# A change to a kernel

A Trainium2 kernel in raw Bass. Each change is traced through the code before it is run; then its result is given, and at the end why.

## The inputs

From the reference program:

~~~python
D_MODEL = 1024
BATCH = 1
SEQ = 256
DEPTH = 2
N_A = DEPTH // 2
N_B = DEPTH - N_A
N_DENSE = (DEPTH + 1) // 2
N_MOE = DEPTH // 2
GLA_HEADS = 4
GLA_DK = D_MODEL // 2 // GLA_HEADS
GLA_DV = D_MODEL // GLA_HEADS
GLA_QK = GLA_HEADS * GLA_DK
GLA_V = GLA_HEADS * GLA_DV
GLA_GATE_RANK = 16
GLA_GATE_NORM = 16.0
GLA_CHUNK = 64
GLA_IN = 2 * GLA_QK + GLA_V + GLA_GATE_RANK + GLA_V
SB_HEADS = 8
SB_HEAD_DIM = D_MODEL // SB_HEADS
SB_BLOCK = 128
FFN_DIM = 2816
N_EXPERTS = 8
TOP_K = 2
EXPERT_DIM = 3584
RMS_EPS = 1e-6
HEAD_DIM = 64
A_HEADS = 16
A_WIDTH = A_HEADS * HEAD_DIM
DILATED_PAIRS = ((128, 1), (512, 4), (2048, 16))
B_HEADS = D_MODEL // (2 * HEAD_DIM)
B_QK_WIDTH = 2 * B_HEADS * HEAD_DIM
B_V_DIM = 2 * HEAD_DIM
B_WIDTH = B_HEADS * B_V_DIM
IN_WIDTHS = (A_WIDTH, A_WIDTH, A_WIDTH, A_WIDTH,
             B_QK_WIDTH, B_QK_WIDTH, B_WIDTH, B_WIDTH,
             D_MODEL, D_MODEL)
IN_TOTAL = sum(IN_WIDTHS)
ROPE_THETA = 500000.0
ROPE_DIM = HEAD_DIM // 4
def setup_inputs(seed=0):
    out = dict(first_inputs(seed))
    for name, value in second_inputs(seed + 1).items():
        if name != "x":
            out[name + "_2"] = value
    return out
def setup_inputs(seed=0):
    import zlib
    import numpy as np
    out = dict(_drawn_inputs(seed))
    spreads = {}
    factors = {'norm_w_2': 3.996, 'lambda_k1_2': 3.127, 'subln_w_2': 8.0}
    for name, (base, spread) in spreads.items():
        noise = np.random.default_rng([zlib.crc32(name.encode()), seed]).standard_normal(out[name].shape)
        drawn = base * np.exp(spread * noise) if base else spread * noise
        out[name] = jnp.asarray(drawn.astype(out[name].dtype))
    for name, factor in factors.items():
        out[name] = (out[name] * factor).astype(out[name].dtype)
    return out
~~~

## The kernel

This version passes the check below. Parts that the changes do not touch are left out, as marked.

~~~python
import math
from contextlib import ExitStack, nullcontext
import concourse.bass as bass
from concourse import mybir
F32 = mybir.dt.float32
F32R = mybir.dt.float32r
I32 = mybir.dt.int32
ALU = mybir.AluOpType
ACT = mybir.ActivationFunctionType
AX = mybir.AxisListType.X
P = 128
D = 1024
S = 256
TT = S // P
KC = D // P
# ... lines 16 to 25 left out
FC = 256
# ... lines 27 to 29 left out
A_H, A_HD = 16, 64
B_H, B_HD = 8, 64
NEG = -1e30
SLOT = 4 * 512
SPLIT = 3
# ... lines 35 to 40 left out
G_HEAD = G_BGATE + GLA_H
# ... lines 42 to 59 left out
        self.sem = ctx.enter_context(nc.semaphore(name))
        self.base = 0
    def at(self, n):
        return self.base + n
    def close(self, n):
        self.base += n
# ... lines 66 to 77 left out
    def close(self, **counts):
        for name, n in counts.items():
            self.of[name].close(n)
# ... lines 81 to 90 left out
        self.last = {}
# ... lines 92 to 110 left out
        self.last[name] = n
# ... lines 112 to 117 left out
        (dst, src), = self.parts.pop(0)[0]
# ... lines 119 to 131 left out
    def round_tile(self, act, place, memory, landed, value, before, first_half=None):
# ... lines 133 to 167 left out
def build(nc, I, out, stop=None, cap=CAP):
    with ExitStack() as ctx:
        K = Core()
        K.nc, K.I, K.ctx, K.cap = nc, I, ctx, cap
        K.block = ctx.enter_context(nc.Block())
        def sb(name, shape, dt=F32):
            return room(ctx, nc, name, shape, dt)
        K.h = sb("h", [P, TT, D])
        K.xT = (sb("xT_high", [P, KC, S], F32R), sb("xT_low", [P, KC, S], F32R))
        K.xn = sb("xn", [P, TT, D])
        K.ring = sb("ring", [P, RING, SLOT])
        high, low = sb("w_high", [P, SPLIT, SLOT], F32R), sb("w_low", [P, SPLIT, SLOT], F32R)
        K.consts = sb("consts_sb", [P, N_CONST])
        K.gains = sb("gains_sb", [P, N_GAINS])
        K.stat, K.sums, K.sums2 = sb("stat", [P, 4, TT]), sb("sums", [P, 2, TT]), sb("sums_again", [P, 2, TT])
        K.rstd, K.rstd1 = sb("rstd", [P, TT]), sb("rstd_first", [P, TT])
        K.bank = [ctx.enter_context(nc.psum_tensor(f"bank{i}", [P, 512], F32)) for i in range(8)]
        K.W = Stream(nc, ctx, "w_", high, low)
        K.s_x00, K.s_x01, K.s_half, K.s_x1, K.s_ident, K.s_consts, K.s_out = (ctx.enter_context(nc.semaphore(n)) for n in ("x_loaded_00", "x_loaded_01", "first_half_landed", "x_loaded_1", "ident_loaded", "consts_loaded", "out_stored"))
        K.mm, K.evac_act, K.evac_dve = (Sem(nc, ctx, n) for n in ("matmul", "evac_act", "evac_dve"))
        K.norm = {n: Sem(nc, ctx, n) for n in ("sumsq", "var", "std", "rstd", "xT_psum", "xT_high", "xT_low", "rowed", "sumsq2", "chain_norm", "std2",
                                               "h_scaled", "scaled_first", "scaled")}
        K.norm["chain"] = K.norm["chain_norm"]
        K.wr = tuple(sb("route_w_" + n, [P, KC, N_EXPERTS], F32R) for n in ("high", "low"))
        K.s_wr_high, K.s_wr_low = (ctx.enter_context(nc.semaphore("route_w_" + n)) for n in ("rounded", "rest"))
        K.gains_twice = sb("gains_twice", [P, KC])
        K.s_twice = ctx.enter_context(nc.semaphore("gains_twice"))
        K.w_router = sb("w_router", [P, KC, N_EXPERTS])
        K.s_router = ctx.enter_context(nc.semaphore("moe_router_loaded"))
        K.s_rows = ctx.enter_context(nc.semaphore("rows_loaded"))
        K.s_rowed = ctx.enter_context(nc.semaphore("rows_times_norm"))
        K.row_of_norm, K.row_last = sb("row_of_norm", [P, D]), sb("row_last", [P, D])
        K.lam_in = sb("lam_in", [P, 2, 4, B_HD])
        K.sems = {}
# ... lines 202 to 206 left out
        K.hy = K.sems
        K.const = lambda name: K.consts[:, C_AT[name][0]:C_AT[name][0] + C_AT[name][1]]
        K.ident = K.const("ident")
        K.slots = [(i, K.ring[:, i, :]) for i in range(RING)]
        before_hybrid = ctx.enter_context(ExitStack())
        wide = room(before_hybrid, nc, "ring_wide", [P, RING_WIDE - RING, SLOT], F32)
        K.slots_wide = K.slots + [(RING + i, wide[:, i, :]) for i in range(RING_WIDE - RING)]
# ... lines 214 to 281 left out
def plan_proj(K, name, n, slots, head=False, given=0):
# ... lines 283 to 290 left out
SB_BLOCKS = ((0, 0), (1, D), (3, 512), (4, D + 512), (2, 2 * D), (5, 2 * D + 512))
def plan_weights(K):
    I, wide = K.I, K.slots_wide
    K.t_gla = plan_proj(K, "gla_in_tiles", 6, wide, True)
    K.t_gla_out = plan_proj(K, "gla_out_tiles", 2, wide, True)
    K.t_ffn = {u: K.W.plan(wide, tile_parts(I["ffn_tiles"][i])) for i, u in enumerate(step_order(FFN_STEPS))}
    K.t_sb = [K.W.plan(wide, tile_parts(I["sb_in_tiles"][2 * SB_BLOCKS[j][0] + half])) for j, half in tile_order(6, True)]
    K.t_sb_out = plan_proj(K, "sb_out_tiles", 2, wide, True)
def wait_all(eng, waits):
    for sem, n in waits:
# ... lines 301 to 304 left out
class Turn:
    def __init__(self, K, targets, banks, ready):
        self.K, self.targets, self.banks, self.ready, self.nt = K, targets, banks, ready, len(targets)
        self.base = {}
# ... lines 309 to 312 left out
    def wait(self, eng, name, n):
        eng.wait_ge(self.K.norm[name].sem, self.base[name] + n)
# ... lines 315 to 320 left out
    def pe(self, pe, n):
        K = self.K
        for t in range(TT):
            pe.wait_ge(*self.ready(n, t))
            transposes(K.nc, K, K.bank[self.banks[n][t]], [K.h[:, t, (4 * n + c) * P:(4 * n + c + 1) * P] for c in range(4)]).then_inc(
                K.norm["xT_psum"].sem, 1)
# ... lines 327 to 330 left out
    def act(self, act, n):
        K = self.K
        for j, (_, dst) in enumerate(self.targets):
            for t in range(TT):
                if j:
                    self.wait(act, "xT_low", self.part(n, j - 1, t))
                else:
                    self.wait(act, "xT_psum", 2 * n + t + 1)
                for c in range(4):
                    last = K.nc.scalar.activation(self.piece(dst[0], n, t, c), K.bank[self.banks[n][t]][:, c * P:(c + 1) * P], ACT.Copy,
                                                  scale=self.gain(j, n, c))
                last.then_inc(K.norm["xT_high"].sem, 1)
    def dve(self, dve, n):
        K = self.K
        for j, (_, dst) in enumerate(self.targets):
            for t in range(TT):
                self.wait(dve, "xT_high", self.part(n, j, t))
                for c in range(4):
                    last = K.nc.vector.scalar_tensor_tensor(out=self.piece(dst[1], n, t, c), in0=K.bank[self.banks[n][t]][:, c * P:(c + 1) * P],
                                                            scalar=self.gain(j, n, c), in1=self.piece(dst[0], n, t, c).bitcast(F32),
                                                            op0=ALU.mult, op1=ALU.subtract)
                last.then_inc(K.norm["xT_low"].sem, 1)
    def squares(self, act, n, scratch=None):
        K = self.K
# ... lines 355 to 366 left out
        self.K.nc.vector.scalar_tensor_tensor(out=self.K.stat[:, 0, :], in0=self.K.sums[:, 0, :], scalar=EPS * D, in1=self.K.sums[:, 1, :],
                                              op0=ALU.add, op1=ALU.add).then_inc(self.K.norm["var"].sem, 1)
# ... lines 369 to 373 left out
        self.K.nc.vector.reciprocal(self.K.rstd[:], self.K.stat[:, 1, :]).then_inc(self.K.norm["rstd"].sem, 1)
# ... lines 375 to 382 left out
        K = self.K
# ... lines 384 to 391 left out
        K = self.K
# ... lines 393 to 397 left out
        K = self.K
        self.wait(dve, "rowed", 2)
        K.nc.vector.tensor_scalar(K.h[:, 1, 0:512], K.h[:, 1, 0:512], K.rstd[:, 1:2], None, ALU.mult).then_inc(K.norm["scaled"].sem, 1)
        K.nc.vector.scalar_tensor_tensor(out=K.h[:, 1, 512:D], in0=K.h[:, 1, 512:D], scalar=K.rstd[:, 1:2], in1=self.row[:, 512:D],
                                         op0=ALU.mult, op1=ALU.mult).then_inc(K.norm["scaled"].sem, 1)
class TurnTwice(Turn):
# ... lines 404 to 411 left out
        K = self.K
# ... lines 413 to 418 left out
        K = self.K
# ... lines 420 to 423 left out
    def inverse(self, dve):
        K, n = self.K, 0
        def then(ins):
            nonlocal n
            n += 1
            ins.then_inc(K.norm["chain"].sem, 1)
            self.wait(dve, "chain", n)
# ... lines 431 to 436 left out
        K.nc.vector.tensor_scalar(K.stat[:, 2, :], K.stat[:, 2, :], 1.0 / D, EPS, ALU.mult, ALU.add).then_inc(K.norm["chain"].sem, 1)
    def root_again(self, act):
        self.wait(act, "chain", 5)
        self.K.nc.scalar.activation(self.K.stat[:, 3, :], self.K.stat[:, 2, :], ACT.Sqrt).then_inc(self.K.norm["std2"].sem, 1)
    def inverse_again(self, dve):
        K = self.K
        self.wait(dve, "std2", 1)
        K.nc.vector.reciprocal(K.stat[:, 3, :], K.stat[:, 3, :]).then_inc(K.norm["chain"].sem, 1)
        self.wait(dve, "chain", 6)
        K.nc.vector.tensor_tensor(K.rstd[:], K.stat[:, 3, :], K.rstd1[:], ALU.mult).then_inc(K.norm["rstd"].sem, 1)
# ... lines 447 to 459 left out
        K = self.K
        for t in range(TT):
            for n in range(2):
                cols = slice(512 * n, 512 * (n + 1))
                K.nc.vector.tensor_scalar(K.h[:, t, cols], K.h[:, t, cols], K.rstd1[:, t:t + 1], None, ALU.mult).then_inc(K.norm["h_scaled"].sem, 1)
# ... lines 465 to 471 stand in the diff
    W.taken += 2 * n
    lhs = lhs if isinstance(lhs, list) else [lhs] * n
    add = dst is None
    if add:
        assert n == 2
        dst = lambda j, t: K.h[:, t, 512 * j:512 * (j + 1)]
    order = tile_order(n, head)
    with nullcontext(K.block) as block:
# ... lines 480 to 483 left out
        def _(pe):
            wait_all(pe, lhs_ready)
            for v, (j, half) in enumerate(order):
                tile = first + v
                for t, evac in enumerate((K.evac_act, K.evac_dve)):
                    if j >= 2 and half == 0:
                        pe.wait_ge(evac.sem, evac.at(j - 1))
                    if head and j < 2:
                        if half == 0 and (j, t) != (0, 0):
                            pe.wait_ge(*head.ready(1, j))
                        head.operand(pe, half, t, target(j))
                    last = block_half(nc, K.bank[(2 * j + t) % 4], lhs[j], W, tile % SPLIT, t, half, pe, tile + 1)
                    if t == 1:
                        last.then_inc(W.used, 1)
                    elif half == 1:
# ... lines 499 to 504 left out
        def _(act):
# ... lines 506 to 508 left out
            for v, (j, half) in enumerate(order):
# ... lines 510 to 517 left out
                if half == 1 and not add:
                    act.wait_ge(K.mm.sem, K.mm.at(j + 1))
                    nc.scalar.activation(dst(j, 0), K.bank[(2 * j) % 4][:], ACT.Copy, scale=K.rstd[:, 0:1]).then_inc(K.evac_act.sem, 1)
                W.prepare(act, "act", first + v + 1 + SPLIT)
        @block.vector
        def _(dve):
# ... lines 524 to 526 left out
            for v, (j, half) in enumerate(order):
                if head and v == 0:
                    head.dve(dve, 1)
                if head and v == 1:
                    head.dve_rest(dve)
# ... lines 532 to 537 stand in the diff
                    if add:
                        dve.wait_ge(K.mm.sem, K.mm.at(j + 1))
                        nc.vector.tensor_tensor(dst(j, 0), K.bank[(2 * j) % 4][:], dst(j, 0), ALU.add).then_inc(K.evac_act.sem, 1)
                    dve.wait_ge(W.used, first + v + 1)
                    b = K.bank[(2 * j + 1) % 4]
                    if add:
                        nc.vector.tensor_tensor(dst(j, 1), b[:], dst(j, 1), ALU.add).then_inc(K.evac_dve.sem, 1)
                    else:
                        nc.vector.tensor_scalar(dst(j, 1), b[:], K.rstd[:, 1:2], None, ALU.mult).then_inc(K.evac_dve.sem, 1)
                W.prepare(dve, "dve", first + v + 1 + SPLIT)
    for s in (K.mm, K.evac_act, K.evac_dve):
        s.close(n)
def added(K):
    base = (K.evac_act.base, K.evac_dve.base)
    return lambda n, t: ((K.evac_dve if t else K.evac_act).sem, base[t] + n + 1)
def block_half(nc, bank, lhs, W, place, t, half, pe, number):
    for k in range(4):
        if t == 0 and k % 2 == 0:
            pe.wait_ge(W.split if k else W.split_first, number)
        kk = 4 * half + k
        last = matmul3(nc, bank[:], tuple(x[:, kk, t * P:(t + 1) * P] for x in lhs), W.operand(place, slice(k * 512, (k + 1) * 512)),
                       start=(kk == 0), stop=(kk == KC - 1))
    return last
def transposes(nc, K, bank, srcs, width=P):
    for j, src in enumerate(srcs):
        last = nc.tensor.transpose(bank[:, j * width:(j + 1) * width], src, K.ident)
    return last
def gla(K, head):
    nc, W, B = K.nc, K.W, K.bank
    first, first_out = K.t_gla[0], K.t_gla_out[0]
    order = tile_order(6, True)
    assert first == W.taken == 0 and first_out == 12
    W.taken += 16
    with ExitStack() as ctx:
# ... lines 572 to 575 left out
        U = sb("gla_u", [P, TT, 2 * GLA_QK + 2 * GLA_V])
        w_lr = sb("gla_w_lr", [P, KC, GLA_RANK])
        w_lr3 = tuple(room(ctx, nc, "gla_w_lr_" + n, [P, KC, GLA_RANK], F32R) for n in ("high", "low"))
# ... lines 579 to 603 left out
        heads = lambda g: (2 * g, 2 * g + 1)
# ... lines 605 to 607 left out
        tail = Turn(K, [(K.gains[:, G_FFN0:G_FFN0 + KC], K.xT)], ((4, 5), (6, 7)),
                    lambda n, t: ((K.evac_dve.sem, in_dve + 6 + n + 1) if t else (K.evac_act.sem, in_act + 6 + n + 1)))
# ... lines 610 to 612 left out
        YT_BANK = {(0, 0): 0, (0, 1): 1, (1, 0): 5, (1, 1): 4}
# ... lines 614 to 620 left out
        with nullcontext(K.block) as block:
# ... lines 622 to 629 left out
            def _(pe):
                def tile_in(tile, t):
                    j, half = order[tile]
                    if j >= 2 and half == 0:
                        evac, base = ((K.evac_act, in_act), (K.evac_dve, in_dve))[t]
# ... lines 635 to 668 left out
                def score(g):
# ... lines 670 to 703 left out
                def tile_out(j, half, t):
                    tile = first_out + tile_order(2, True).index((j, half))
                    pe.wait_ge(ev["merged"], ev.at("merged", out_index(half, t)))
                    if j and half == 0:
                        projected(pe, 5)
                    return block_half(nc, B[2 * j + t], K.xT, W, tile % SPLIT, t, half, pe, tile + 1)
# ... lines 710 to 727 left out
                score(0)
                tile_in(7, 1)
                turn_ke(0)
                score(1)
# ... lines 732 to 747 left out
                tile_in(10, 1)
                tile_in(11, 0)
                turn_y(0, 0)
                turn_y(0, 1)
# ... lines 752 to 760 stand in the diff
                tail.pe(pe, 0)
                tile_out(1, 1, 0).then_inc(ev["out"], 1)
                tile_out(1, 1, 1).then_inc(W.used, 1)
            @block.scalar
            def _(act):
                n = 0
                def then(ins):
                    nonlocal n
                    n += 1
                    ins.then_inc(ev["chain_b"], 1)
# ... lines 771 to 773 left out
                def block_out(j):
                    act.wait_ge(K.mm.sem, K.mm.at(j + 1))
                    nc.scalar.activation(U[:, 0, 512 * j:512 * (j + 1)], B[(2 * j) % 4][:], ACT.Copy, scale=K.rstd[:, 0:1]).then_inc(K.evac_act.sem, 1)
                def ke_out(g):
                    act.wait_ge(ev["turned"], ev.at("turned", g + 1))
                    nc.scalar.activation(kend[:, :, 2 * P * g:2 * P * (g + 1)], pair(B[5 + 2 * g]), ACT.Copy).then_inc(ev["pT"], 1)
                def squares(g, t):
                    act.wait_ge(ev["values"], ev.at("values", out_index(g, t)))
                    for hd in heads(g):
# ... lines 783 to 787 left out
                def silu(g):
                    projected(act, 4 + g)
                    x = U[:, :, 512 * (4 + g):512 * (5 + g)]
                    nc.scalar.activation(x, x, ACT.Silu).then_inc(ev["silu"], 1)
                def y_high(g, t):
                    act.wait_ge(ev["ogT"], ev.at("ogT", out_index(g, t)))
                    act.wait_ge(W.used, 11 + g)
                    for c in range(2):
                        ins = nc.scalar.activation(K.xT[0][:, 4 * g + c:4 * g + 4:2, t * P:(t + 1) * P], quad(B[YT_BANK[g, t]])[:, c:4:2, :], ACT.Copy,
                                                   scale=K.gains[:, G_HEAD + c:G_HEAD + c + 1])
                    ins.then_inc(ev["oT_high"], 1)
# ... lines 799 to 852 left out
            def _(dve):
# ... lines 854 to 864 left out
                def masked(g):
# ... lines 866 to 868 left out
                def next_state(g, n_):
# ... lines 870 to 872 left out
                    for hd in heads(g):
                        kv = pair(B[KV_BANK[g, n_]])[:, hd % 2, :]
                        if n_ == 0:
                            ins = nc.vector.tensor_copy(state[:, 0, hd, :], kv)
                        else:
                            c = n_ * GLA_C + GLA_C - 1
                            ins = nc.vector.scalar_tensor_tensor(out=state[:, n_, hd, :], in0=state[:, n_ - 1, hd, :], scalar=eb[:, hd, c:c + 1],
# ... lines 880 to 892 left out
                def y_low(g, t):
                    dve.wait_ge(ev["oT_high"], ev.at("oT_high", out_index(g, t)))
                    for c in range(2):
                        part = (slice(None), slice(4 * g + c, 4 * g + 4, 2), slice(t * P, (t + 1) * P))
                        ins = nc.vector.scalar_tensor_tensor(out=K.xT[1][part], in0=quad(B[YT_BANK[g, t]])[:, c:4:2, :],
# ... lines 898 to 926 left out
                for g in range(2):
                    bias = K.gains[:, G_BGATE + 2 * g:G_BGATE + 2 * g + 2].unsqueeze(2).broadcast_to([P, 2, S])
                    ins = nc.vector.tensor_tensor(za[:, 2 * g:2 * g + 2, :], pair(B[6 + g]), bias, ALU.add)
# ... lines 930 to 947 left out
                for g in range(2):
                    dve.wait_ge(ev["qk_turned"], ev.at("qk_turned", 2 * g + 2))
                    dve.wait_ge(ev["exp"], ev.at("exp", 2))
# ... lines 951 to 954 left out
                masked(0)
                block_out(3)
                tiles(10)
                masked(1)
# ... lines 959 to 986 left out
        K.mm.close(6)
        K.evac_act.close(8)
        K.evac_dve.close(8)
        ev.close(exp=2, z=1, ln=1, silu=2, values=4, oT_high=4, head_var=2, head_std=2, squared=8, score=2, qk_turned=4, yb=8, out=3,
                 chain=4, chain_b=2, turned=2, pT=2, masked=2, values_out=6, sigmoid=1, merged=4)
    return tail
def ffn(K, head):
    nc, W, B = K.nc, K.W, K.bank
    N, first = FFN_STEPS, W.taken
    W.taken += 3 * N
    number = K.t_ffn
    with ExitStack() as ctx:
# ... lines 999 to 1004 stand in the diff
                    lambda n, t: (f["added"], first_added + 2 * n + t + 1))
        with nullcontext(K.block) as block:
            @block.sync
# ... lines 1008 to 1010 left out
            def _(pe):
                def gate_up(c, half):
                    tile = number["guB" if half else "guA", c]
# ... lines 1014 to 1022 stand in the diff
                            last.then_inc(f["gu"], 1)
                        if (c, half, t) == (0, 0, 0):
                            head.pe(pe, 1)
                def turn(c):
                    pe.wait_ge(f["hid"], f.at("hid", 2 * c + 2))
                    if c >= 2:
                        pe.wait_ge(f["hT"], f.at("hT", c - 1))
                    transposes(nc, K, B[6 + c % 2], [hid[:, c % 2, t, part * P:(part + 1) * P] for part in range(2) for t in range(TT)]).then_inc(f["tp"], 1)
# ... lines 1031 to 1059 left out
            def _(act):
# ... lines 1061 to 1071 left out
                for c in range(N):
# ... lines 1073 to 1075 left out
                    for t in range(TT):
                        if t == 0:
                            act.wait_ge(f["gu"], f.at("gu", c + 1))
                        else:
# ... lines 1080 to 1086 stand in the diff
                high_turned(N - 1)
                W.prepare(act, "act", number["dn", N - 2] + 1 + SPLIT)
                tail.act(act, 0)
                tail.squares(act, 0)
            @block.vector
            def _(dve):
# ... lines 1093 to 1109 left out
                for c in range(N):
                    if c:
                        low_turned(c - 1)
                    W.prepare(dve, "dve", number["guA", c] + 1 + SPLIT)
                    for t in range(TT):
# ... lines 1115 to 1121 stand in the diff
                        W.prepare(dve, "dve", number["dn", c - 1] + 1 + SPLIT)
                low_turned(N - 1)
# ... lines 1124 to 1131 stand in the diff
def stick_breaking(K, head):
    nc, B, W = K.nc, K.bank, K.W
    W3 = 3 * P
    first, first_out = K.t_sb[0], K.t_sb_out[0]
    order, out_order = tile_order(6, True), tile_order(2, True)
    assert first == W.taken and first_out == first + 12
    W.taken += 16
    with ExitStack() as ctx:
# ... lines 1140 to 1143 left out
        lhs = [K.xT, xq, K.xT, xq, K.xT, K.xT]
        dst = lambda j, t: U[:, t, SB_BLOCKS[j][1]:SB_BLOCKS[j][1] + 512]
# ... lines 1146 to 1150 left out
        e = Sems(K, ("turned", "q_out", "k_out", "score", "abs", "expn", "ln", "zp", "keep", "mkeep", "beta", "stay", "logw", "exp", "weights", "values",
                     "oT_high", "oT", "out"))
        SC = SB_HD ** -0.5
        in_act, in_dve = K.evac_act.base, K.evac_dve.base
        tail = Turn(K, [(K.gains[:, G_FFN1:G_FFN1 + KC], K.xT)], ((4, 5), (6, 7)),
                    lambda n, t: ((K.evac_dve.sem, in_dve + 6 + n + 1) if t else (K.evac_act.sem, in_act + 6 + n + 1)))
# ... lines 1157 to 1159 left out
        mask2 = K.const("sbmask").unsqueeze(1).broadcast_to([P, 2, W3])
        def projected(eng, j):
            eng.wait_ge(K.evac_act.sem, in_act + j + 1)
            eng.wait_ge(K.evac_dve.sem, in_dve + j + 1)
        with nullcontext(K.block) as block:
# ... lines 1165 to 1168 left out
            def _(pe):
                def tile_in(v, t):
                    j, half = order[v]
                    if j >= 2 and half == 0:
                        evac, base = ((K.evac_act, in_act), (K.evac_dve, in_dve))[t]
                        pe.wait_ge(evac.sem, base + j - 1)
# ... lines 1175 to 1178 left out
                    last = block_half(nc, B[(2 * j + t) % 4], lhs[j], W, (first + v) % SPLIT, t, half, pe, first + v + 1)
                    if t == 1:
                        last.then_inc(W.used, 1)
                    elif half == 1:
# ... lines 1183 to 1194 left out
                def score(i):
# ... lines 1196 to 1204 left out
                        nc.tensor.matmul(z[:, S:W3], kT[:, h, P:S], qT[:, h, P:S], start=True, stop=True).then_inc(e["score"], 1)
# ... lines 1206 to 1231 left out
                def tile_out(j, half, t):
                    tile = first_out + out_order.index((j, half))
                    pe.wait_ge(e["oT"], e.at("oT", 2 * half + 2))
                    if half == 0:
                        projected(pe, 4 + j)
                    return block_half(nc, B[2 * j + t], oT, W, tile % SPLIT, t, half, pe, tile + 1)
# ... lines 1238 to 1371 left out
                    nc.vector.tensor_copy(kT[:, 2 * i:2 * i + 2, :].rearrange("p h s -> p (h s)"), B[4][:]).then_inc(e["k_out"], 1)
# ... lines 1373 to 1394 left out
                    nc.vector.tensor_tensor(mw[:, i % 2, :, :], beta[:, i % 2, :, :], mask2, ALU.mult).then_inc(e["weights"], 1)
# ... lines 1396 to 1473 left out
        e.close(turned=8, q_out=4, k_out=4, score=8, ln=4, exp=4, values=4, weights=4, oT_high=4, out=3)
    return tail
def next_tile(K, u):
    j, half = tile_order(20, True)[u]
# ... lines 1478 to 1492 left out
    nc, W, B = K.nc, K.W, K.bank
    E, N, PAIRS = N_EXPERTS, MOE_STEPS, N_PAIRS
# ... lines 1495 to 1505 left out
        W.slot = 0
# ... lines 1507 to 1526 left out
        sg = sb("silu", [P, 2, FC])
        hid = sb("hidden", [P, 2, FC])
# ... lines 1529 to 2013 left out
QA, KA, VA, ZA, QB, KB, VB, ZB, GA, GB = range(10)
BEFORE_A, BESIDE_A, BESIDE_B = (QA, KA, VA), (QB, KB, ZA, ZB, VB), (GA, GB)
SECTION_AT = {VA: 0, ZA: 1, QB: 2, KB: 3, ZB: 4, VB: 5, KA: 4, QA: 5}
def plan_hybrid(K, layer):
    blocks = plan_proj(K, f"hy{layer}_tiles", 20, K.slots, True, 0 if layer else SPLIT)
# ... lines 2019 to 2022 left out
class Beside:
# ... lines 2024 to 2029 left out
    def pe(self, pe, v):
        K, W, j, half = self.K, self.K.W, v // 2, v % 2
        for t, evac in enumerate((K.evac_act, K.evac_dve)):
            if half == 0:
                pe.wait_ge(evac.sem, evac.at(j))
            last = block_half(K.nc, self.banks[t], self.lhs[j], W, (self.first + v) % SPLIT, t, half, pe, self.first + v + 1)
            if t == 1:
                last.then_inc(W.used, 1)
            elif half == 1:
                last.then_inc(K.mm.sem, 1)
    def act(self, act, v):
        K, j = self.K, v // 2
        if v % 2:
            act.wait_ge(K.mm.sem, K.mm.at(j + 1))
            K.nc.scalar.activation(self.dst(j, 0), self.banks[0][:], ACT.Copy,
                                   scale=1.0 if j in self.unscaled else K.rstd[:, 0:1]).then_inc(K.evac_act.sem, 1)
        K.W.prepare(act, "act", self.first + v + 1 + SPLIT)
    def dve(self, dve, v):
        K, j = self.K, v // 2
        if v % 2:
            dve.wait_ge(K.W.used, self.first + v + 1)
            if j in self.unscaled:
                last = K.nc.vector.tensor_copy(self.dst(j, 1), self.banks[1][:])
            else:
                last = K.nc.vector.tensor_scalar(self.dst(j, 1), self.banks[1][:], K.rstd[:, 1:2], None, ALU.mult)
            last.then_inc(K.evac_dve.sem, 1)
        K.W.prepare(dve, "dve", self.first + v + 1 + SPLIT)
    def close(self):
        for sem in (self.K.mm, self.K.evac_act, self.K.evac_dve):
            sem.close(self.n)
def rope(nc, vec, chain, x, cos, sin, tmp):
    a, b = x[:, :, :, 0:8], x[:, :, :, 8:16]
    c, s = (r.rearrange("p (t j) -> p t j", t=TT).unsqueeze(2).broadcast_to([P, TT, A_H, 8]) for r in (cos, sin))
    ac, bs, as_, bc = (tmp[:, 256 * i:256 * (i + 1)].rearrange("p (t h j) -> p t h j", t=TT, h=A_H) for i in range(4))
    vec.tensor_tensor(ac, a, c, ALU.mult)
    vec.tensor_tensor(bs, b, s, ALU.mult)
    vec.tensor_tensor(as_, a, s, ALU.mult)
    chain(vec.tensor_tensor(bc, b, c, ALU.mult))
    vec.tensor_tensor(a, ac, bs, ALU.subtract)
    chain(vec.tensor_tensor(b, as_, bc, ALU.add))
def hybrid(K, layer, head):
# ... lines 2071 to 2090 left out
    with ExitStack() as ctx:
# ... lines 2092 to 2094 left out
        U = sb("u", [P, TT, 6 * D], ctx=ctx)
        lam = sb("lam", [P, 8], ctx=ctx)
        hs = sb("headstat", [P, 4, TT * B_H], ctx=ctx)
        ya = tuple(sb(f"yaT_{half}", [P, KC, S], F32R, ctx) for half in ("high", "low"))
        kT, qT = sb("kT", [P, KC, S]), sb("qT", [P, KC, S])
        sc = sb("sc", [P, 2, 2, W3])
# ... lines 2101 to 2104 left out
        den = sb("den", [P, TT, A_H])
        den2 = sb("den2", [P, 2, 2, 2])
        rden = sb("rden", [P, TT, A_H])
        scale2 = sb("scale2", [P, 2, 2, 2])
        lam_in = K.lam_in[:, layer]
        sec = lambda i: U[:, :, SECTION_AT[i] * D:(SECTION_AT[i] + 1) * D]
        E = K.hy
        oT = K.xn[:].rearrange("p t d -> p (t d)").rearrange("p (c s) -> p c s", c=KC)
# ... lines 2113 to 2115 left out
        def section(sections, where=lambda s: s):
            return lambda j, t: sec(where(sections[j // 2]))[:, t, 512 * (j % 2):512 * (j % 2 + 1)]
        def wait(eng, name, n):
            eng.wait_ge(E[name].sem, E[name].at(n))
        def close(**counts):
            for name, n in counts.items():
                E[name].close(n)
        def turn_pair(q, k, g, banks):
            for src, b in ((sec(q), banks[0]), (sec(k), banks[1])):
                transposes(nc, K, B[b], [src[:, t, c * P:(c + 1) * P] for c in (2 * g, 2 * g + 1) for t in range(TT)]).then_inc(E["qk_turned"].sem, 1)
        def take_q(act, dst, g, n, bank):
            wait(act, "qk_turned", 2 * n + 1)
            nc.scalar.activation(dst(2, 2 * g), B[bank][:], ACT.Copy).then_inc(E["q_out"].sem, 1)
        def take_k(dve, dst, g, n, bank):
            wait(dve, "qk_turned", 2 * n + 2)
            nc.vector.tensor_copy(dst(2, 2 * g), B[bank][:]).then_inc(E["k_out"].sem, 1)
        def scores(bank, q, k, c, row):
            q, k = q(1, c)[row:row + 64, :], k(1, c)[row:row + 64, :]
# ... lines 2134 to 2148 stand in the diff
        with nullcontext(K.block) as block:
            @block.sync
            def _(sync):
                W.issue(sync)
            @block.tensor
            def _(pe):
                def two_scores(h):
                    if h % 4 == 0:
                        wait(pe, "q_out", h // 4 + 1)
                        wait(pe, "k_out", h // 4 + 1)
                    if h:
                        wait(pe, "masked", 2 * h)
                    q, k = a_q(1, h // 2), a_k(1, h // 2)
                    for t, cols in PARTS:
                        for m in range(2):
                            rows = slice(64 * m, 64 * m + 64)
                            last = nc.tensor.matmul(B[SCORE_BANK[m]][:, cols], q[rows, t * P:(t + 1) * P], k[rows, 0:(t + 1) * P], start=True, stop=True)
                            if t:
                                last.then_inc(E["score"].sem, 1)
                def turn(h):
                    wait(pe, "weights", h + 1)
                    if h:
                        wait(pe, "pT", h)
                    transposes(nc, K, B[1], [pc[:, h % 2, i * P:(i + 1) * P] for i in range(3)]).then_inc(E["turned"].sem, 1)
# ... lines 2173 to 2180 stand in the diff
                    bank = B[2 + h // 4 % 2]
                    for s_block in range(TT):
                        for m in range(2):
                            v = sec(VA)[:, s_block, (h + m) * 64:(h + m + 1) * 64]
                            rows, at = slice(64 * m, 64 * m + 64), S * (h // 2 % 2)
                            if s_block == 0:
                                nc.tensor.matmul(bank[rows, at:at + S], v, pT[:, m, 0:S], start=True, stop=False, skip_group_check=True)
# ... lines 2188 to 2204 stand in the diff
                    if 0 <= i < A_H and i % 2 == 0:
                        two_scores(i)
                    if 0 <= i - 2 < A_H:
                        turn(i - 2)
                    for g in PAIR_B_AT.get(i, ()):
                        if g == 0:
                            wait(pe, "roped_b", 1)
                            wait(pe, "first_out", 3)
                        elif g == 3:
                            wait(pe, "masked", 2 * A_H)
                        else:
# ... lines 2216 to 2223 stand in the diff
                    for t, cols in PARTS:
                        wait(act, "masked", 2 * h + t + 1)
                        nc.scalar.activation(sc[:, h % 2, 0, cols], sc[:, h % 2, 0, cols], ACT.Exp, bias=nm[:, h % 2, 0, t:t + 1],
                                             scale=-1.0, accum_out=den[:, t, h:h + 1]).then_inc(E["exp"].sem, 1)
                def out(h):
                    wait(act, "turned", h + 1)
# ... lines 2230 to 2232 left out
                for i in range(-1, STEPS_A - 1):
                    if i in PAIR_AT:
                        take_q(act, a_q, PAIR_AT[i], PAIR_AT[i], PAIR_BANKS[PAIR_AT[i]][0])
                    if 0 <= i < A_H:
                        exp(i)
                    if 0 <= i - 2 < A_H:
# ... lines 2239 to 2254 stand in the diff
                    ins.then_inc(E["chain"].sem, 1)
                    E["chain"].close(1)
                    dve.wait_ge(E["chain"].sem, E["chain"].base)
                def mask(h):
                    wait(dve, "score", h + 1)
                    if h >= 2:
                        wait(dve, "weights", h - 1)
                    for t, cols in PARTS:
                        nc.vector.tensor_tensor_reduce(out=sc[:, h % 2, 0, cols], in0=B[SCORE_BANK[h % 2]][:, cols], in1=K.const("dilneg")[:, cols],
                                                       scale=-(A_HD ** -0.5), scalar=3e38, op0=ALU.add, op1=ALU.min,
                                                       accum_out=nm[:, h % 2, 0, t:t + 1]).then_inc(E["masked"].sem, 1)
                def weigh(h):
                    if h >= 2:
                        wait(dve, "turned", h - 1)
                    wait(dve, "exp", 2 * h + 2)
                    chain(nc.vector.reciprocal(rden[:, :, h:h + 1], den[:, :, h:h + 1]))
                    for t, cols in PARTS:
                        ins = nc.vector.tensor_scalar(pc[:, h % 2, cols], sc[:, h % 2, 0, cols], rden[:, t, h:h + 1], None, ALU.mult)
                    ins.then_inc(E["weights"].sem, 1)
# ... lines 2274 to 2284 stand in the diff
                    if 0 <= i < A_H:
                        mask(i)
                    if 0 <= i - 1 < A_H:
                        weigh(i - 1)
# ... lines 2289 to 2292 left out
                    if i == LAM_AT - 1:
                        dve.wait_ge(K.s_rows, 160)
                        for j in range(2):
                            nc.vector.tensor_tensor_reduce(out=lam_in[:, 2 * j, :], in0=lam_in[:, 2 * j, :], in1=lam_in[:, 2 * j + 1, :], scale=1.0,
                                                           scalar=0.0, op0=ALU.mult, op1=ALU.add, accum_out=lam[:, j:j + 1]).then_inc(E["lam_dot"].sem, 1)
                    if i == LAM_AT + 1:
                        wait(dve, "lam_exp", 1)
                        nc.vector.scalar_tensor_tensor(out=lam[:, 4:5], in0=lam[:, 3:4], scalar=-lam_init, in1=lam[:, 2:3],
                                                       op0=ALU.add, op1=ALU.subtract).then_inc(E["lam"].sem, 1)
                    beside.dve(dve, i + 1)
            @block.gpsimd
            def _(pool):
                def chain(ins):
                    ins.then_inc(E["chain_b"].sem, 1)
                    E["chain_b"].close(1)
                    pool.wait_ge(E["chain_b"].sem, E["chain_b"].base)
                pool.wait_ge(K.s_consts, 16)
                heads = lambda i: sec(i).rearrange("p t (h c) -> p t h c", c=B_HD)
                for i in (QB, KB):
                    n = 2 * (BESIDE_A.index(i) + 1)
                    pool.wait_ge(K.evac_act.sem, K.evac_act.at(n))
                    pool.wait_ge(K.evac_dve.sem, K.evac_dve.at(n))
# ... lines 2315 to 2321 stand in the diff
        in_gates = section(BESIDE_B, gates.get)
        proj_a = sec(KB)[:, :, 0:512]
        beside = Beside(K, K.t_beside_b + [K.t_beside_b[-1] + 2], lambda j, t: in_gates(j, t) if j < 4 else proj_a[:, t, :], (B[6], B[7]),
                        [K.xT] * 4 + [ya], (4,))
# ... lines 2326 to 2330 left out
        tile_at = [v * STEPS_B // (2 * beside.n) for v in range(2 * beside.n)]
# ... lines 2332 to 2334 left out
        def weigh_heads(dve, chain, g, std):
            wait(dve, "head_std", std)
            chain(nc.vector.reciprocal(group(3, g), group(2, g)))
            wait(dve, "silu", 0)
            for t in range(TT):
                for h in range(4 * g, 4 * g + 4):
                    o, i = slice(h * P, (h + 1) * P), t * B_H + h
                    ins = nc.vector.scalar_tensor_tensor(out=ob[:, t, o], in0=ob[:, t, o], scalar=hs[:, 3, i:i + 1], in1=sec(ZB)[:, t, o],
                                                         op0=ALU.mult, op1=ALU.mult)
            ins.then_inc(E["yb"].sem, 1)
        with nullcontext(K.block) as block:
# ... lines 2346 to 2349 left out
            def _(pe):
                def score(h):
                    for m in range(2):
                        if h:
                            wait(pe, "masked", 4 * (h - 1) + 2 * m + 2)
                        scores(B[m], b_q, b_k, h, 64 * m).then_inc(E["score"].sem, 1)
                def turn(h):
                    wait(pe, "weights", h + 1)
                    if h:
                        wait(pe, "pT", h)
                    transposes(nc, K, B[2], [pc[:, h % 2, i * P:(i + 1) * P] for i in range(3)]).then_inc(E["turned"].sem, 1)
                def values(h):
# ... lines 2362 to 2364 left out
                    b, v = B[3 + h % 2], sec(VB)[:, :, h * P:(h + 1) * P]
# ... lines 2366 to 2368 left out
                def turn_za(j):
                    if j:
                        wait(pe, "ya", j)
                    transposes(nc, K, B[5], [sec(ZA)[:, t, c * P:(c + 1) * P] for c in (2 * j, 2 * j + 1) for t in range(TT)]).then_inc(E["qk_turned"].sem, 1)
                for name in ("q_out", "k_out", "first_out", "silu"):
# ... lines 2374 to 2388 left out
            def _(act):
                def exp(h):
                    for m in range(2):
                        for t, cols in PARTS:
                            wait(act, "masked", 4 * h + 2 * m + t + 1)
                            nc.scalar.activation(sc[:, h % 2, m, cols], sc[:, h % 2, m, cols], ACT.Exp, bias=nm[:, h % 2, m, t:t + 1],
                                                 scale=-1.0, accum_out=den2[:, h % 2, m, t:t + 1]).then_inc(E["exp"].sem, 1)
# ... lines 2396 to 2425 left out
            def _(dve):
                def chain(ins):
                    ins.then_inc(E["chain"].sem, 1)
                    E["chain"].close(1)
                    dve.wait_ge(E["chain"].sem, E["chain"].base)
                def mask(h):
                    if h >= 2:
                        wait(dve, "weights", h - 1)
                    for m in range(2):
                        wait(dve, "score", 2 * h + m + 1)
                        for t, cols in PARTS:
                            nc.vector.tensor_tensor_reduce(out=sc[:, h % 2, m, cols], in0=B[m][:, cols], in1=K.const("causal")[:, cols],
                                                           scale=-(B_HD ** -0.5), scalar=3e38, op0=ALU.add, op1=ALU.min,
# ... lines 2439 to 2580 left out
                def chain(ins):
                    ins.then_inc(E["chain"].sem, 1)
                    E["chain"].close(1)
                    dve.wait_ge(E["chain"].sem, E["chain"].base)
# ... lines 2585 to 2737 left out
~~~

## The check

Each version is built for the chip and then run in the instruction-level simulator with its race detector on. The run must end, and the outputs must be finite and agree with the reference within bounds. A version can fail by a data race, a semaphore race, a deadlock, NaN or inf, wrong values, a read of memory that it has not written, or a refusal by the build. The simulator fills memory that was never written with NaN and refuses most reads of bytes that still belong to an earlier tile.

## Change 1, to the kernel above

~~~diff
--- before.py
+++ after.py
@@ -465,7 +465,7 @@
 def tile_order(n, head):
     first = [(0, 0), (1, 0), (0, 1), (1, 1)] if head else [(0, 0), (0, 1), (1, 0), (1, 1)]
     return first + [(j, half) for j in range(2, n) for half in range(2)]
-def project(K, blocks, lhs, dst=None, head=None, tail=None, lhs_ready=(), target=lambda j: 0):
+def project(K, blocks, lhs, dst=None, head=None, tail=None, lhs_ready=(), target=lambda j: 0, between=None):
     nc, W = K.nc, K.W
     n, first = len(blocks), W.taken
     assert blocks[0] == first
@@ -532,6 +532,8 @@
                     head.scaled(dve)
                 if head and v == 4:
                     head.late(dve)
+                if between:
+                    between(dve, v)
                 if tail and (j, half) == (1, 0):
                     tail.dve(dve, 0)
                 if half == 1:
@@ -752,9 +754,9 @@
                 tile_in(11, 1)
                 tile_out(0, 0, 0)
                 tile_out(0, 0, 1).then_inc(W.used, 1)
-                tile_out(1, 0, 0)
                 turn_y(1, 0)
                 turn_y(1, 1)
+                tile_out(1, 0, 0)
                 tile_out(0, 1, 0).then_inc(ev["out"], 1)
                 tile_out(0, 1, 1).then_inc(ev["out"], 1)
                 tile_out(1, 0, 1).then_inc(W.used, 2)
@@ -999,6 +1001,7 @@
         sg = room(ctx, nc, "ffn_silu", [P, 2, TT, FC], F32)
         hid = room(ctx, nc, "ffn_hidden", [P, 2, TT, FC], F32)
         hT = [room(ctx, nc, "ffn_hiddenT_" + n, [P, 2, 2, S], F32R) for n in ("high", "low")]
+        gu_bank = lambda c, t: B[4 + t] if c else B[t]
         f = Sems(K, dict(gu="score", silu="silu", hid="masked", tp="turned", high="q_out", hT="k_out", down="values", added="product"))
         first_added = f.at("added", 0)
         tail = Turn(K, [(K.gains[:, G_KV:G_KV + KC], K.xT), (K.gains[:, G_ATTN1:G_ATTN1 + KC], K.xq)], ((4, 5), (6, 7)),
@@ -1014,9 +1017,9 @@
                     for t in range(TT):
                         if c == 0:
                             head.operand(pe, half, t)
-                        elif half == 0:
+                        elif half == 0 and c >= 2:
                             pe.wait_ge(f["hid"], f.at("hid", 2 * (c - 1) + t + 1))
-                        last = block_half(nc, B[4 + t], K.xT, W, tile % SPLIT, t, half, pe, tile + 1)
+                        last = block_half(nc, gu_bank(c, t), K.xT, W, tile % SPLIT, t, half, pe, tile + 1)
                         if t == 1:
                             last.then_inc(W.used, 1)
                         elif half:
@@ -1080,7 +1083,7 @@
                             act.wait_ge(W.used, number["guB", c] + 1)
                         if c >= 2:
                             act.wait_ge(f["hid"], f.at("hid", 2 * (c - 2) + t + 1))
-                        nc.scalar.activation(sg[:, c % 2, t, :], B[4 + t][:, 0:FC], ACT.Silu, scale=K.rstd[:, t:t + 1]).then_inc(f["silu"], 1)
+                        nc.scalar.activation(sg[:, c % 2, t, :], gu_bank(c, t)[:, 0:FC], ACT.Silu, scale=K.rstd[:, t:t + 1]).then_inc(f["silu"], 1)
                     W.prepare(act, "act", number["guB", c] + 1 + SPLIT)
                     if 0 < c < N - 1:
                         W.prepare(act, "act", number["dn", c - 1] + 1 + SPLIT)
@@ -1115,7 +1118,7 @@
                         dve.wait_ge(f["silu"], f.at("silu", 2 * c + t + 1))
                         if c >= 2:
                             dve.wait_ge(f["tp"], f.at("tp", c - 1))
-                        nc.vector.scalar_tensor_tensor(out=hid[:, c % 2, t, :], in0=B[4 + t][:, FC:2 * FC], scalar=K.rstd[:, t:t + 1],
+                        nc.vector.scalar_tensor_tensor(out=hid[:, c % 2, t, :], in0=gu_bank(c, t)[:, FC:2 * FC], scalar=K.rstd[:, t:t + 1],
                                                        in1=sg[:, c % 2, t, :], op0=ALU.mult, op1=ALU.mult).then_inc(f["hid"], 1)
                     W.prepare(dve, "dve", number["guB", c] + 1 + SPLIT)
                     if 0 < c < N - 1:
@@ -1124,8 +1127,8 @@
                 add(0, 0)
                 add(0, 1)
                 W.prepare(dve, "dve", number["dn", N - 2] + 1 + SPLIT)
+                tail.dve(dve, 0)
                 add(1, 0)
-                tail.dve(dve, 0)
                 add(1, 1)
     f.close(gu=N, silu=2 * N, hid=2 * N, tp=N, high=N, hT=N, down=3, added=4)
     return tail
@@ -2134,15 +2137,27 @@
             nc.tensor.matmul(bank[:, 0:P], q[:, 0:P], k[:, 0:P], start=True, stop=True)
             return nc.tensor.matmul(bank[:, P:W3], q[:, P:S], k, start=True, stop=True)
         PARTS = ((0, slice(0, P)), (1, slice(P, W3)))
-        project(K, K.t_before_a, K.xT, section(BEFORE_A), head=head)
+        ROPE_AT = {6: QA, 10: KA}
+        projected_before = K.evac_act.base
+        def rope_a(dve, v):
+            def chain(ins):
+                ins.then_inc(E["chain"].sem, 1)
+                E["chain"].close(1)
+                dve.wait_ge(E["chain"].sem, E["chain"].base)
+            if v in ROPE_AT:
+                i = ROPE_AT[v]
+                dve.wait_ge(K.evac_act.sem, projected_before + 2 * (BEFORE_A.index(i) + 1))
+                rope(nc, nc.vector, chain, sec(i).rearrange("p t (h c) -> p t h c", c=A_HD), K.const("cos"), K.const("sin"), sc[:].rearrange("p a b w -> p (a b w)"))
+                dve.sem_inc(E["roped"].sem, 1)
+        project(K, K.t_before_a, K.xT, section(BEFORE_A), head=head, between=rope_a)
         beside = Beside(K, K.t_beside_a, section(BESIDE_A), (B[6], B[7]))
-        PAIR_AT = {-1: 0, 2: 1, 5: 2, 8: 3}
-        PAIR_BANKS = ((4, 3), (4, 3), (4, 3), (4, 2))
+        PAIR_AT = {-1: 0, 2: 1, 5: 2, 7: 3}
+        PAIR_BANKS = ((4, 3), (4, 3), (4, 3), (4, 3))
         PAIR_B_AT = {15: (0,), 16: (1,), 17: (2, 3)}
         PAIR_B_BANKS = ((4, 2), (4, 2), (4, 2), (0, 5))
         SCORE_BANK = (0, 5)
         OUT_AT = {7: 0, 11: 1, 14: 2, 18: 3}
-        LAM_AT, SILU_AT = 6, {12: ZA, 16: ZB}
+        LAM_AT, SILU_AT = 6, {15: ZA, 16: ZB}
         NP = len(PAIR_AT)
         STEPS_A = A_H + 4
         assert STEPS_A == 2 * beside.n
@@ -2173,8 +2188,6 @@
                 def values(h):
                     wait(pe, "pT", h + 2)
                     if h == 4:
-                        wait(pe, "k_out", 3)
-                    if h == 8:
                         wait(pe, "k_out", NP)
                     if h in (8, 12):
                         wait(pe, "first_out", h // 4 - 1)
@@ -2188,17 +2201,14 @@
                             else:
                                 last = nc.tensor.matmul(bank[rows, at + P:at + S], v, pT[:, m, S:W3], start=False, stop=True, skip_group_check=True)
                     last.then_inc(E["values"].sem, 1)
-                beside.pe(pe, 0)
                 for i in range(-1, STEPS_A - 1):
                     if i == -1:
-                        wait(pe, "roped", 1)
+                        wait(pe, "roped", 2)
                     if i in PAIR_AT:
                         g = PAIR_AT[i]
                         if g:
                             wait(pe, "q_out", g)
                             wait(pe, "k_out", g)
-                        if g == 3:
-                            wait(pe, "first_out", 1)
                         turn_pair(QA, KA, g, PAIR_BANKS[g])
                     if 0 <= i - 4 < A_H and i % 2 == 0:
                         values(i - 4)
@@ -2216,8 +2226,7 @@
                             wait(pe, "q_out", NP + g)
                             wait(pe, "k_out", NP + g)
                         turn_pair(QB, KB, g, PAIR_B_BANKS[g])
-                    if i >= 0:
-                        beside.pe(pe, i + 1)
+                    beside.pe(pe, i + 1)
             @block.scalar
             def _(act):
                 def exp(h):
@@ -2239,16 +2248,16 @@
                         out(i - 2)
                     for g in PAIR_B_AT.get(i, ()):
                         take_q(act, b_q, g, NP + g, PAIR_B_BANKS[g][0])
+                    if i == LAM_AT:
+                        wait(act, "lam_dot", 2)
+                        nc.scalar.activation(lam[:, 2:4], lam[:, 0:2], ACT.Exp).then_inc(E["lam_exp"].sem, 1)
+                    beside.act(act, i + 1)
                     if i in SILU_AT:
                         z = SILU_AT[i]
                         n = 2 * (BESIDE_A.index(z) + 1)
                         act.wait_ge(K.evac_act.sem, K.evac_act.at(n))
                         act.wait_ge(K.evac_dve.sem, K.evac_dve.at(n))
                         nc.scalar.activation(sec(z), sec(z), ACT.Silu).then_inc(E["silu"].sem, 1)
-                    if i == LAM_AT:
-                        wait(act, "lam_dot", 2)
-                        nc.scalar.activation(lam[:, 2:4], lam[:, 0:2], ACT.Exp).then_inc(E["lam_exp"].sem, 1)
-                    beside.act(act, i + 1)
             @block.vector
             def _(dve):
                 def chain(ins):
@@ -2274,11 +2283,6 @@
                 def out(g):
                     wait(dve, "values", 2 * g + 2)
                     nc.vector.tensor_copy(oT[:, 2 * g:2 * g + 2, :].rearrange("p c s -> p (c s)"), B[2 + g % 2][:]).then_inc(E["first_out"].sem, 1)
-                heads = lambda i: sec(i).rearrange("p t (h c) -> p t h c", c=A_HD)
-                tmp = sc[:].rearrange("p a b w -> p (a b w)")
-                for i in (QA, KA):
-                    rope(nc, nc.vector, chain, heads(i), K.const("cos"), K.const("sin"), tmp)
-                dve.sem_inc(E["roped"].sem, 1)
                 for i in range(-1, STEPS_A - 1):
                     if i in PAIR_AT:
                         take_k(dve, a_k, PAIR_AT[i], PAIR_AT[i], PAIR_BANKS[PAIR_AT[i]][1])
@@ -2315,7 +2319,7 @@
                     rope(nc, nc.gpsimd, chain, heads(i), K.const("cos"), K.const("sin"), rope_tmp)
                 pool.sem_inc(E["roped_b"].sem, 1)
         beside.close()
-        close(roped=1, roped_b=1, qk_turned=2 * KC, q_out=KC, k_out=KC, score=A_H, masked=2 * A_H, exp=2 * A_H, weights=A_H, turned=A_H,
+        close(roped=2, roped_b=1, qk_turned=2 * KC, q_out=KC, k_out=KC, score=A_H, masked=2 * A_H, exp=2 * A_H, weights=A_H, turned=A_H,
               pT=A_H, values=A_H // 2, silu=2, first_out=4, lam_dot=2, lam_exp=1, lam=1)
         ob = sec(QB)
         gates = {GA: VA, GB: ZA}
~~~

### Trace

**Step 1. Hunks in order.**
- `project` gains `between=None`, called on DVE as `between(dve, v)` before the evacuation of tile v.
- `gla` PE: `tile_out(1, 0, 0)` (bank 2) moves behind `turn_y(1, 0)` and `turn_y(1, 1)` (banks 5, 4).
- `ffn`: `gu_bank(c, t)` is `B[t]` for c = 0, else `B[4 + t]`. The `hid` wait now starts at c = 2, and the PE, ACT and DVE operands follow.
- `ffn` DVE: `tail.dve(dve, 0)` goes ahead of `add(1, 0)`.
- `hybrid`: the rope of QA and KA moves into `project` at v = 6 and v = 10, with scratch `sc` and one `roped` increment each.
- `PAIR_AT` puts pair 3 at i = 7 with banks (4, 3). ZA's silu moves to i = 15.
- `values` keeps one `k_out` wait, at h = 4. The `first_out` wait for g == 3 goes.
- `beside.pe(pe, 0)` moves from before the loop to the end of trip i = -1. The PE waits for `roped` 2.
- ACT: silu comes after `beside.act`. The old DVE rope is gone; `close(roped=2)`.

**Step 2. gla order.** Does `turn_y(1, ·)` need anything from `tile_out(1, 0, 0)`? That call waits on `merged` for half 0 and `projected(pe, 5)`, then writes bank 2. The turns write banks 5 and 4, so they share no bank with it. `y_high(1, t)` waits for `W.used` 12, one below the 13 given by `tile_out(0, 0, 1)`, which stays ahead. The body of `turn_y` is left out. No printed line makes a cycle, and `tile_out(1, 0, 1).then_inc(W.used, 2)` still follows both halves of its tile.

**Step 3. ffn banks.** Who last used banks 0 and 1 before c = 0? gla's output block 0 did. The head's transposes for n = 0 wait for evac counts `in_act + 6 + 0 + 1` and `in_dve + 6 + 0 + 1`, which are the additions that read banks 0 and 1. `head.operand` must follow those transposes for xT to be ready, though its body is left out. At c = 1, banks 4 and 5 held the head's transposes, consumed to form the xT that c = 0 already multiplied. At c = 2, t = 0 the wait is `hid` 3, the c = 1, t = 0 read. `turn(0)` waits for `hid` 2, so a down product fed from it follows both reads of banks 0 and 1. Silu and DVE name the same bank as the PE through `gu_bank`.

**Step 4. ffn tail.** Could `tail.dve(0)` before `add(1, 0)` hang? Its transposes need `added` at `first_added + 1` and `+ 2`, given by `add(0, 0)` and `add(0, 1)`. Both precede it, and so does the last printed `W.prepare`. It needs nothing from `add(1, ·)`.

**Step 5. Rope at v = 6, QA.** The order with a head is 0:(0,0), 1:(1,0), 2:(0,1), 3:(1,1), 4:(2,0), 5:(2,1), 6:(3,0), …, 10:(5,0), 11:(5,1). QA is blocks 0 and 1. The ACT halves are closed by `dve.wait_ge(K.evac_act.sem, projected_before + 2)`. The t = 1 halves were written by DVE itself at v = 2 and 3. Is the v = 3 write waited for? At v = 5 DVE waited for `W.used` first + 6. The PE at that tile had waited only for `evac.at(1)`; it waits for `at(2)` at tile 6. The printed lines give no wait for block 1's DVE write. The Trainium skill's VectorE page says the DRAIN does not make a same-engine read-after-write safe, but also that one intervening DVE op removes the stale read. `W.prepare` and the ring depth are left out and may add an order, so this stays a possible fault. KA at v = 10 has the same shape with block 3, written at v = 7.

**Step 6. The roped count.** Each rope ends in `chain(...)`, so `dve.sem_inc(E["roped"].sem, 1)` follows a completed write. The count reaches 2 at v = 10. At v = 10 j = 5 and half = 0, so block 5 has not yet been evacuated. That happens at v = 11:
`b = K.bank[(2 * j + 1) % 4]` with j = 5 is bank 11 % 4 = 3, read by `nc.vector.tensor_scalar(dst(j, 1), b[:], ...)` after `dve.wait_ge(W.used, first + v + 1)`.

**Step 7. First PE instructions after project.** Previously `beside.pe(pe, 0)` ran first. With half == 0 it waits `evac.at(0)` on both evac semaphores, whose bases `project` had raised by 6, so all six evacuations were complete. The old `roped` also came after them in DVE's stream. Now the PE does, at i = -1:
- `wait(pe, "roped", 2)`, which v = 10 can satisfy;
- g = 0, so `if g:` skips both waits;
- `turn_pair(QA, KA, 0, (4, 3))`: four transposes of Q into `B[4]`, then four of K into `B[3]`;
- only afterwards `beside.pe(pe, 0)` with its `evac.at(0)` waits.

Does anything else order the transposes into `B[3]` after DVE's read of `B[3]` for block 5? The last projection matmul into bank 3 increments `W.used`, and DVE starts its read on that. The PE's printed stream then holds only the `roped` wait. `with nullcontext(K.block)` opens no new block, so no barrier stands there. The PE's own earlier wait, `evac.at(j - 1)` at j = 5, is `at(4)` and covers blocks 0 to 3. The read of block 5 is the sixth evacuation, so bank 3 is overwritten while nothing orders that read before it.

**Step 8. How real the overlap is.** The four Q transposes are short, while the DVE read covers 512 fp32 columns from PSUM. Even where timing spares the values, the two accesses are unordered. The PSUM page says a TensorE write together with a VectorE read of one bank and quadrant raises `PSUM_COLLISION`. Bank 4 is not touched by the projection blocks, whose banks are 0 to 3.

**Step 9. Remaining loop.** Pair 3 at i = 7 into bank 3: the PE waits for `q_out` 3 and `k_out` 3, so pair 2 has left banks 4 and 3. `values(4)`, at i = 8, uses bank 3 after `k_out` NP = 4; pair 3 was issued at i = 7, so no cycle arises. For ZA, blocks 4 and 5 end with tile 11, evacuated at i = 10, so silu at i = 15 is served. ZB's blocks 6 and 7 end with tile 15, at i = 14. ZB's section 4 overwrites KA from i = 12, long after pair 3. The `beside` tiles still run 0 to 19.

**Step 10. Weighing.** The missing order on bank 3 at the start of the section beside A follows from printed lines on every schedule. The same-engine read in step 5 is only possible, and if reported would be the same class. No wait was found that can never be met. The forecast is a data race between PE's K transposes into `B[3]` and DVE's evacuation of projection block 5, t = 1.

Verdict before the run: it fails with a data race (chance of passing: 5 in 100).

### Result

The version failed with a data race.

~~~text
PsumBankConflict: PSUM bank conflict (core 0): DVE READ(bank3) and the earlier PE WRITE(bank3) both use PSUM bank 3, partitions 0-31, and nothing orders them: the earlier instruction is PE instruction #6689 and engine DVE is only synchronized with PE instructions through #6681.
Prior Instruction I-19158 :  PE Matmult out=[dt.float32@bank3_set+384:[[512, 128], [1, 128]]] in=[dt.float32@consts_sb_set:[[2144, 128], [1, 128]], dt.float32@hy0_u_set+10368:[[12288, 128], [1, 128]]] start_tensor_calc=True stop_tensor_calc=True is_transpose=True tile_size=(128, 128) tile_position=(0, 0)  update:S[qk_turned]++1
Current Instruction I-19105 : DVE TensorScalarPtr wait:S[w_used]>=413 out=[dt.float32@hy0_u_set+6656:[[12288, 128], [1, 512]]] in=[dt.float32@bank3_set:[[512, 128], [1, 512]], dt.float32@rstd_set+1:[[2, 128], [1, 1]]] op0=AluOpType.mult reverse0=False op1=AluOpType.bypass reverse1=False apply_transpose=False is_tensor_scalar_addr=False is_scalar_tensor_tensor=False is_tensor_tensor_scan=False negate_second_output=False  update:S[evac_dve]++1
~~~

## Trying a fix

Step 7 found it: PE Matmult I-19158 is a K transpose into bank3, and DVE I-19105 is block 5's evacuation, waiting w_used 413. PE must wait for the sixth evac_dve before the pair. Step 5's possible missing waits for DVE's own QA and KA evacuations are mended too.

~~~diff
--- before.py
+++ after.py
@@ -2139,5 +2139,5 @@
         PARTS = ((0, slice(0, P)), (1, slice(P, W3)))
         ROPE_AT = {6: QA, 10: KA}
-        projected_before = K.evac_act.base
+        projected_before, projected_before_dve = K.evac_act.base, K.evac_dve.base
         def rope_a(dve, v):
             def chain(ins):
@@ -2148,4 +2148,5 @@
                 i = ROPE_AT[v]
                 dve.wait_ge(K.evac_act.sem, projected_before + 2 * (BEFORE_A.index(i) + 1))
+                dve.wait_ge(K.evac_dve.sem, projected_before_dve + 2 * (BEFORE_A.index(i) + 1))
                 rope(nc, nc.vector, chain, sec(i).rearrange("p t (h c) -> p t h c", c=A_HD), K.const("cos"), K.const("sin"), sc[:].rearrange("p a b w -> p (a b w)"))
                 dve.sem_inc(E["roped"].sem, 1)
@@ -2205,4 +2206,5 @@
                     if i == -1:
                         wait(pe, "roped", 2)
+                        pe.wait_ge(K.evac_dve.sem, K.evac_dve.at(0))
                     if i in PAIR_AT:
                         g = PAIR_AT[i]
~~~

After project closes six blocks, evac_dve.at(0) is the count given by block 5's read of bank 3, so the K transposes follow it. That evacuation needs no later PE work, so no cycle arises. The rope waits name increments already issued by DVE at v = 3 and v = 7. The remaining risk is a second fault that this one hid, in left-out lines of gla, ffn or the loop beside A. Chance of passing: 87 in 100.

The patched version passed the check.

The run confirms that `pe.wait_ge(K.evac_dve.sem, K.evac_dve.at(0))` closes the reported conflict in the simulator; the patched version was not run on a chip. It cures the fault and keeps the change. It orders slightly more than the fault needs: the Q transposes into bank 4 wait too, while a wait between the Q and K transposes would cover bank 3. The two rope waits were not tested alone, so their need is unproven.

## Why change 1 failed

The deciding rule, in the message and the Trainium skill's PSUM page, is that two engines in one bank and quadrant need an order. Before the change `beside.pe(pe, 0)` gave it: its `evac.at(0)` waits ran ahead of the first pair. By that page a chip may raise `PSUM_COLLISION` and return wrong data. Finished sums overwritten before DVE reads them are a second risk (values not shown).

The trace in hindsight. Steps 6 and 7 decided it, and both hold: the rope count is complete before block 5's evacuation, and the remaining PE waits stop short of that read.

Step 5 left a possible same-engine fault, since `W.prepare` is left out. The VectorE page's remark on one intervening DVE op is a measurement, not an order to rely on. Steps 2 and 3 rested partly on the unseen bodies of `turn_y`, `head.operand` and the down products. The pass settles those for the simulator only.

To carry over. When a producer moves earlier, or a block holding waits moves behind new writes, list every bank or buffer whose accesses the old wait also ordered. Then find, for the first later access to each, an order that still places it after the last conflicting access, by one wait or through a chain of them.
